# Rework of mixer scratch tiles, forget-gate layout, gate prefetch and filler interleaving in the hybrid layer kernel

A Trainium2 kernel in Tile, reviewed for correctness before it was run.

## The reference

~~~python
import math
import jax, jax.numpy as jnp
from jax import lax
import numpy as np
D_MODEL = 2048
BATCH = 1
SEQ = 512
DEPTH = 1
GLA_HEADS = 4
GLA_DK = 128
GLA_DV = 256
GLA_RANK = 16
GLA_TAU = 16.0
GLA_CHUNK = 64
DIFF_HEADS = 4
DIFF_DQK = 128
DIFF_DV = 2 * DIFF_DQK
Q_BLOCK = 128
D_FF = 5632
CONV_W = 3
EPS = 1e-6
GLA_QK = GLA_HEADS * GLA_DK
GLA_V = GLA_HEADS * GLA_DV
DIFF_QK = DIFF_HEADS * 2 * DIFF_DQK
DIFF_V = DIFF_HEADS * DIFF_DV
MIX_WIDTH = GLA_V + DIFF_V
IN_SPLITS = (GLA_QK, GLA_QK, GLA_V, GLA_V, GLA_RANK, DIFF_QK, DIFF_QK, DIFF_V)
IN_COLS = sum(IN_SPLITS)
kernel_name = 'hybrid_gla_diffattn_convffn'
def rmsnorm(x, g):
    xf = x.astype(jnp.float32)
    y = xf * lax.rsqrt(jnp.mean(xf * xf, axis=-1, keepdims=True) + EPS)
    return (y * g.astype(jnp.float32)).astype(x.dtype)
def gla_chunked(q, k, v, log_a):
    B, S = q.shape[0], q.shape[1]
    n = S // GLA_CHUNK
    def to_chunks(t):
        t = t.astype(jnp.float32).reshape(B, n, GLA_CHUNK, GLA_HEADS, t.shape[-1])
        return jnp.transpose(t, (1, 0, 3, 2, 4))
    qc = to_chunks(q * (GLA_DK ** -0.5))
    kc, vc, ac = to_chunks(k), to_chunks(v), to_chunks(log_a)
    causal = jnp.tril(jnp.ones((GLA_CHUNK, GLA_CHUNK), dtype=bool))
    def step(state, inp):
        qi, ki, vi, ai = inp
        b = jnp.cumsum(ai, axis=2)
        o_inter = jnp.einsum('bhcd,bhde->bhce', qi * jnp.exp(b), state)
        diff = b[:, :, :, None, :] - b[:, :, None, :, :]
        decay = jnp.exp(jnp.where(causal[:, :, None], diff, -jnp.inf))
        scores = jnp.einsum('bhid,bhjd,bhijd->bhij', qi, ki, decay)
        o_intra = jnp.einsum('bhij,bhje->bhie', scores, vi)
        b_last = b[:, :, -1:, :]
        state = (jnp.exp(b_last[:, :, 0, :])[..., None] * state
                 + jnp.einsum('bhcd,bhce->bhde', ki * jnp.exp(b_last - b), vi))
        return state, o_inter + o_intra
    s0 = jnp.zeros((B, GLA_HEADS, GLA_DK, GLA_DV), jnp.float32)
    _, o = lax.scan(step, s0, (qc, kc, vc, ac))
    return jnp.transpose(o, (1, 0, 3, 2, 4)).reshape(B, S, GLA_HEADS, GLA_DV)
def diff_attention(q, k, v, lam):
    B, S = q.shape[0], q.shape[1]
    nb = S // Q_BLOCK
    slopes = jnp.asarray(2.0 ** (-8.0 * np.arange(1, DIFF_HEADS + 1) / DIFF_HEADS), jnp.float32)
    qb = jnp.transpose(q.reshape(B, nb, Q_BLOCK, DIFF_HEADS, 2, DIFF_DQK), (1, 0, 2, 3, 4, 5))
    k_pos = jnp.arange(S, dtype=jnp.int32)
    scale = DIFF_DQK ** -0.5
    def block(args):
        qi, bi = args
        q_pos = bi * Q_BLOCK + jnp.arange(Q_BLOCK, dtype=jnp.int32)
        dist = q_pos[:, None] - k_pos[None, :]
        bias = -slopes[:, None, None] * dist.astype(jnp.float32)
        s = jnp.einsum('bqhcd,bkhcd->bhcqk', qi, k,
                       preferred_element_type=jnp.float32) * scale + bias[None, :, None]
        s = jnp.where(dist >= 0, s, -jnp.inf)
        p = jax.nn.softmax(s, axis=-1)
        a = p[:, :, 0] - lam * p[:, :, 1]
        return jnp.einsum('bhqk,bkhe->bqhe', a, v.astype(jnp.float32))
    o = lax.map(block, (qb, jnp.arange(nb, dtype=jnp.int32)))
    return jnp.transpose(o, (1, 0, 2, 3, 4)).reshape(B, S, DIFF_HEADS, DIFF_DV)
def token_mixer(h, w_in, w_alpha_up, b_alpha, gla_norm, lambda_q1, lambda_k1,
                lambda_q2, lambda_k2, diff_norm, w_o, lambda_init):
    B, S, _ = h.shape
    proj = h @ w_in
    offs = np.cumsum((0,) + IN_SPLITS)
    gq, gk, gv, gg, ga, dq, dk, dv = [proj[..., int(offs[i]):int(offs[i + 1])]
                                      for i in range(len(IN_SPLITS))]
    log_a = jax.nn.log_sigmoid((ga @ w_alpha_up + b_alpha).astype(jnp.float32)) / GLA_TAU
    o_a = gla_chunked(gq.reshape(B, S, GLA_HEADS, GLA_DK), gk.reshape(B, S, GLA_HEADS, GLA_DK),
                      gv.reshape(B, S, GLA_HEADS, GLA_DV), log_a.reshape(B, S, GLA_HEADS, GLA_DK))
    gate = jax.nn.silu(gg.astype(jnp.float32)).reshape(B, S, GLA_HEADS, GLA_DV)
    o_a = (rmsnorm(o_a, gla_norm) * gate).reshape(B, S, GLA_V)
    f32 = jnp.float32
    lam = (jnp.exp(jnp.sum(lambda_q1.astype(f32) * lambda_k1.astype(f32)))
           - jnp.exp(jnp.sum(lambda_q2.astype(f32) * lambda_k2.astype(f32))) + lambda_init)
    o_b = diff_attention(dq.reshape(B, S, DIFF_HEADS, 2, DIFF_DQK),
                         dk.reshape(B, S, DIFF_HEADS, 2, DIFF_DQK),
                         dv.reshape(B, S, DIFF_HEADS, DIFF_DV), lam)
    o_b = (rmsnorm(o_b, diff_norm) * (1.0 - lambda_init)).reshape(B, S, DIFF_V)
    o = jnp.concatenate([o_a, o_b], axis=-1).astype(h.dtype)
    return o @ w_o
def conv_ffn(h, w_ffn_in, conv_w, conv_b, w_ffn_out):
    S = h.shape[1]
    up = h @ w_ffn_in
    a, b = up[..., :D_FF], up[..., D_FF:]
    a_pad = jnp.pad(a, ((0, 0), (CONV_W - 1, 0), (0, 0)))
    a = (conv_w[0] * a_pad[:, 0:S] + conv_w[1] * a_pad[:, 1:S + 1]
         + conv_w[2] * a_pad[:, 2:S + 2] + conv_b)
    return (jax.nn.gelu(a, approximate=True) * b) @ w_ffn_out
def setup_inputs(seed: int = 0) -> dict:
    key = jax.random.key(seed)
    ks = jax.random.split(key, 20)
    nrm = lambda k, shape: jax.random.normal(k, shape, jnp.float32)
    gain = lambda k, n: 1.0 + 0.1 * nrm(k, (DEPTH, n))
    return {
        'x': nrm(ks[0], (BATCH, SEQ, D_MODEL)),
        'attn_pre_norm': gain(ks[1], D_MODEL),
        'w_in': nrm(ks[2], (DEPTH, D_MODEL, IN_COLS)) * D_MODEL ** -0.5,
        'w_alpha_up': nrm(ks[3], (DEPTH, GLA_RANK, GLA_QK)) * GLA_RANK ** -0.5,
        'b_alpha': 0.1 * nrm(ks[4], (DEPTH, GLA_QK)),
        'gla_norm': gain(ks[5], GLA_DV),
        'lambda_q1': 0.1 * nrm(ks[6], (DEPTH, DIFF_DQK)),
        'lambda_k1': 0.1 * nrm(ks[7], (DEPTH, DIFF_DQK)),
        'lambda_q2': 0.1 * nrm(ks[8], (DEPTH, DIFF_DQK)),
        'lambda_k2': 0.1 * nrm(ks[9], (DEPTH, DIFF_DQK)),
        'diff_norm': gain(ks[10], DIFF_DV),
        'w_o': nrm(ks[11], (DEPTH, MIX_WIDTH, D_MODEL)) * MIX_WIDTH ** -0.5,
        'attn_post_norm': gain(ks[12], D_MODEL),
        'ffn_pre_norm': gain(ks[13], D_MODEL),
        'w_ffn_in': nrm(ks[14], (DEPTH, D_MODEL, 2 * D_FF)) * D_MODEL ** -0.5,
        'conv_w': nrm(ks[15], (DEPTH, CONV_W, D_FF)) * CONV_W ** -0.5,
        'conv_b': 0.02 * nrm(ks[16], (DEPTH, D_FF)),
        'w_ffn_out': nrm(ks[17], (DEPTH, D_FF, D_MODEL)) * D_FF ** -0.5,
        'ffn_post_norm': gain(ks[18], D_MODEL),
    }
def reference(x, attn_pre_norm, w_in, w_alpha_up, b_alpha, gla_norm, lambda_q1, lambda_k1,
              lambda_q2, lambda_k2, diff_norm, w_o, attn_post_norm, ffn_pre_norm, w_ffn_in,
              conv_w, conv_b, w_ffn_out, ffn_post_norm):
    for l in range(DEPTH):
        lambda_init = 0.8 - 0.6 * math.exp(-0.3 * l)
        h = rmsnorm(x, attn_pre_norm[l])
        m = token_mixer(h, w_in[l], w_alpha_up[l], b_alpha[l], gla_norm[l], lambda_q1[l],
                        lambda_k1[l], lambda_q2[l], lambda_k2[l], diff_norm[l], w_o[l], lambda_init)
        x = x + rmsnorm(m, attn_post_norm[l])
        h = rmsnorm(x, ffn_pre_norm[l])
        f = conv_ffn(h, w_ffn_in[l], conv_w[l], conv_b[l], w_ffn_out[l])
        x = x + rmsnorm(f, ffn_post_norm[l])
    return x
_drawn_inputs = setup_inputs
def setup_inputs(seed=0):
    import zlib
    import numpy as np
    out = dict(_drawn_inputs(seed))
    spreads = {}
    factors = {'conv_b': 4.942}
    for name, (base, spread) in spreads.items():
        noise = np.random.default_rng([zlib.crc32(name.encode()), seed]).standard_normal(out[name].shape)
        drawn = base * np.exp(spread * noise) if base else spread * noise
        out[name] = __import__('jax').numpy.asarray(drawn.astype(out[name].dtype))
    for name, factor in factors.items():
        out[name] = (out[name] * factor).astype(out[name].dtype)
    return out
~~~

## The kernel before

This version passed the check below.

Parts that the change does not touch are left out, as marked.

~~~python
import math
from contextlib import ExitStack
import concourse.bass as bass
import concourse.tile as tile
from concourse import mybir
from concourse.masks import make_identity
from concourse._compat import with_exitstack
F32 = mybir.dt.float32
F32R = mybir.dt.float32r
U8 = mybir.dt.uint8
AF = mybir.ActivationFunctionType
ALU = mybir.AluOpType
AX = mybir.AxisListType
PSUM = bass.MemoryType.PSUM
P = 128
D = 2048
S = 512
NT = S // P
KT = D // P
EPS = 1e-6
GH, GDK, GDV, RANK = 4, 128, 256, 16
TAU = 16.0
DH, DQK, DDV = 4, 128, 256
DFF = 5632
NF = DFF // P
LAMBDA_INIT = 0.8 - 0.6 * math.exp(0.0)
C_GQ, C_GK, C_GV, C_GG, C_GA, C_DQ, C_DK, C_DV = 0, 512, 1024, 2048, 3072, 3088, 4112, 5136
GR = 1024
LEVELS = [64, 32, 16, 8, 4, 2, 1]
@with_exitstack
def hybrid_layer(ctx: ExitStack, tc: tile.TileContext, x, attn_pre_norm, w_in, w_alpha_up, b_alpha,
# ... lines 32 to 42 left out
    ET = mybir.EngineType
    IN_ORDER = {ET.PE, ET.Activation, ET.DVE, ET.Pool}
# ... lines 45 to 49 left out
    const = ctx.enter_context(tc.tile_pool(name="const", bufs=1))
    small = ctx.enter_context(tc.tile_pool(name="small", bufs=8, side="right"))
    few = ctx.enter_context(tc.tile_pool(name="few", bufs=1, side="right"))
    psm = ctx.enter_context(tc.tile_pool(name="psm", bufs=4, space=PSUM))
    psa = ctx.enter_context(tc.tile_pool(name="psa", bufs=4, space=PSUM))
    ident = few.tile([P, P], F32, name="ident")
    make_identity(nc, ident)
    nhalf = few.tile([P, 4], F32, name="nhalf")
    nc.vector.memset(nhalf, -0.5)
    pad = const.tile([P, 32], F32, name="pad")
    nc.vector.memset(pad, 0.0)
    ah = const.tile([P, NT, KT, P], F32R, name="ah")
    al = const.tile([P, NT, KT, P], F32R, name="al")
    wpool = ctx.enter_context(tc.tile_pool(name="w", bufs=3))
    def bank(pool=None):
        return (pool or psa).tile([P, 512], F32, name="bank", tag="bank")
# ... lines 66 to 81 left out
    def load(src, a, by=None):
        raw = wpool.tile([P, GR], F32, name="raw", tag="raw", bufs=4)
        (by or nc.sync).dma_start(out=raw.rearrange("p (a b) -> p a b", a=a), in_=src)
        return raw
    LEVEL, APART, APART_N = (0, 0), (16, 112), (112, 112)
    RS = GR + P
    place_w = [LEVEL]
    ring = wpool.tile([P, 7 * GR], F32R, name="ring", bufs=1)
# ... lines 90 to 94 left out
    def spare_halves(pool):
        if pool == "rt":
            return [rp.tile([P, GR], F32R, name=n, tag="rt", bufs=4) for n in ("xhi", "xlo")]
# ... lines 98 to 101 left out
        return [pool.tile([P, GR], F32R, name=n, tag=n, bufs=4) for n in ("xhi", "xlo")]
# ... lines 103 to 115 left out
    def rsqrt_mean(ss, n, width=1):
        t = small.tile([P, width], F32, name="ms", tag="ms")
        nc.gpsimd.tensor_scalar(t, ss, 1.0 / n, EPS, ALU.mult, ALU.add)
        r = small.tile([P, width], F32, name="rs", tag="rs")
        nc.gpsimd.tensor_tensor(r, t, nhalf[:, :width], ALU.pow)
        return r
    def split(hi, lo, src):
        act(hi, src, AF.Copy)
        tt(lo, src, hi.bitcast(F32), ALU.subtract)
# ... lines 125 to 153 left out
    def mm_n(banks, t, g, w):
        for k in range(2):
# ... lines 156 to 159 left out
            mm(banks[t], al[:, t, s, :], w[0][:, k, :], start=False, stop=sp)
    def proj_n(w3, col, emit, order=tuple(range(KT)), first=0, banks=None):
        if banks is None:
            banks = [bank(psm) for _ in range(NT)]
        for g in range(first, KT // 2):
            w = granule(w3[:, order[2 * g]:order[2 * g] + 2, col:col + 512], 2)
            for t in range(NT):
                mm_n(banks, t, g, w)
                if g == KT // 2 - 1:
                    emit(t, banks[t])
            step()
    dram = ctx.enter_context(tc.tile_pool(name="dram", bufs=1, space=bass.MemoryType.DRAM))
    boot = ExitStack()
    bp = boot.enter_context(tc.tile_pool(name="boot", bufs=6))
    def big8(name, dt=F32):
        return bp.tile([P, 2048], dt, name=name, tag="big8", bufs=6)
    def first_half(c):
        gb = big8("gb")
        jb = bp.tile([P, 1024], F32, name="jb", tag="jb", bufs=1)
# ... lines 179 to 193 left out
        def square(t):
            ss = small.tile([P, 2], F32, name="ss2", tag="ss2", bufs=4)
            for i in range(2):
                act(jb, xts[t][:, H2[i]], AF.Square, accum_out=ss[:, i:i + 1])
            sm = small.tile([P, 1], F32, name="ss", tag="ss")
# ... lines 199 to 255 left out
    HK = KT // 2
    gvd = [dram.tile([P, NT, 512], F32, name=f"gvd{c}") for c in range(2)]
    dvd = [dram.tile([P, NT, 512], F32, name=f"dvd{c}") for c in range(2)]
    gqd, gkd = ([dram.tile([P, 2, S], F32, name=f"{n}{i}") for i in range(2)] for n in ("gqd", "gkd"))
    dqd, dkd = ([dram.tile([P, 2, S], F32, name=f"{n}{i}") for i in range(DH)] for n in ("dqd", "dkd"))
    bcd = [dram.tile([P, S], F32, name=f"bcd{h}") for h in range(GH)]
    oad = [dram.tile([P, NT, GDV], F32, name=f"oad{h}") for h in range(GH)]
    dstd = [dram.tile([P, 2, S], F32, name=f"dstd{h}") for h in range(DH)]
    ogd = dram.tile([P, NT, 512], F32, name="ogd")
    boot.close()
    mixer = ExitStack()
    sp = mixer.enter_context(tc.tile_pool(name="sums", bufs=1))
    mx = mixer.enter_context(tc.tile_pool(name="mx", bufs=4))
    sums = {n: [sp.tile([P, 2, HK, P], F32R, name=f"in_{n}{v}") for v in "hl"] for n in ("s5", "s2", "s3")}
# ... lines 270 to 272 left out
    def wide(name):
        return mx.tile([P, GR], F32, name=name, tag="rm", bufs=2)
    def block_tile(name):
        return mx.tile([P, 512], F32, name=name, tag="ub", bufs=5)
    def qk_tile(name):
        return mx.tile([P, S], F32, name=name, tag="qk", bufs=4)
    def tmp(name):
        return mx.tile([P, S], F32, name=name, tag="tmp", bufs=4)
    def quarter(name):
        return mx.tile([P, 256], F32, name=name, tag="w1", bufs=3)
    def row_tile(name):
        return mx.tile([P, GDV], F32, name=name, tag="jk", bufs=3)
    masks = mx.tile([P, 7, 4 * 64], U8, name="masks", tag="md", bufs=1)
    for li, hs in enumerate(LEVELS):
        nb = 64 // hs
        m = quarter("m")[:, :64]
        nc.vector.memset(m, 1.0)
        nc.gpsimd.affine_select(m, m, [[-2 * hs, nb], [0, hs]], ALU.is_ge, 0.0, base=0, channel_multiplier=1)
        nc.gpsimd.affine_select(m, m, [[2 * hs, nb], [0, hs]], ALU.is_ge, 0.0, base=hs - 1, channel_multiplier=-1)
        nc.vector.tensor_copy(masks[:, li, :].rearrange("p (c x) -> p c x", c=4),
                              m[:, None, :].to_broadcast([P, 4, 64]))
    gnb = mx.tile([P, GDV], F32, name="gnb", tag="nb", bufs=1)
    bcast_row(gnb, gla_norm[0])
    ts(gnb, gnb, GDK ** -0.5, None, ALU.mult)
    lam = few.tile([P, 1], F32, name="lam")
    lt = tmp("lt").rearrange("p (a d) -> p a d", a=4)
    for i, v in enumerate((lambda_q1, lambda_k1, lambda_q2, lambda_k2)):
        bcast_row(lt[:, i, :], v[0])
    lp = quarter("lp").rearrange("p (a d) -> p a d", a=2)
    ltv = lt.rearrange("p (a b) d -> p a b d", b=2)
    tt(lp, ltv[:, :, 0, :], ltv[:, :, 1, :], ALU.mult)
    ls = small.tile([P, 2], F32, name="ls", tag="ls", bufs=1)
    nc.vector.reduce_sum(ls, lp, axis=AX.X)
    le = small.tile([P, 2], F32, name="le", tag="le", bufs=1)
    act(le, ls, AF.Exp)
    tt(lam, le[:, 0:1], le[:, 1:2], ALU.subtract)
    ts(lam, lam, LAMBDA_INIT, None, ALU.add)
    cols = few.tile([P, 4 + 4 * NF], F32, name="cols")
    rows = tmp("rows")[:NF, :].rearrange("p (a d) -> p a d", a=4)
    ba = quarter("ba")[:4, :P]
    dma(ba, b_alpha[0].rearrange("(h d) -> h d", d=P))
    for i in range(3):
        dma(rows[:, i, :], conv_w[0, i].rearrange("(f d) -> f d", d=P))
    dma(rows[:, 3, :], conv_b[0].rearrange("(f d) -> f d", d=P))
    cb = bank()
    nc.tensor.transpose(cb[:, 0:4], ba, ident[:4, :4])
    for i in range(4):
        nc.tensor.transpose(cb[:, 4 + i * NF:4 + (i + 1) * NF], rows[:, i, :], ident[:NF, :NF])
    nc.vector.tensor_copy(cols, cb[:, :4 + 4 * NF])
    def conv_col(i, f):
        return cols[:, 4 + i * NF + f:4 + i * NF + f + 1]
    s7raw = []
    def flat(name):
        return wide(name).rearrange("p (k c) -> p k c", c=P)
    def in_blocks(i):
        return [[v[:, 2 * r + i, HK * c:HK * (c + 1), :].bitcast(F32) for v in (ah, al)]
                for r in range(2) for c in range(2)]
    s3raw = []
    def first_sums():
        for i in range(2):
            a11, a12, a21, a22 = in_blocks(i)
# ... lines 334 to 336 left out
            tt(q, q, a22[1], ALU.subtract)
            split(sums["s5"][0][:, i], sums["s5"][1][:, i], q)
            yield
            tt(q, q, a11[0], ALU.subtract)
            tt(q, q, a11[1], ALU.subtract)
            split(sums["s2"][0][:, i], sums["s2"][1][:, i], q)
            s3raw.append(q)
            yield
    def last_sums():
        for i, q in enumerate(s3raw):
            a11, a12, a21, a22 = in_blocks(i)
            tt(q, q, a12[0], ALU.add)
            tt(q, q, a12[1], ALU.add)
            split(sums["s3"][0][:, i], sums["s3"][1][:, i], q)
            yield
            r = flat("r")
            tt(r, a11[0], a21[0], ALU.subtract)
            tt(r, r, a11[1], ALU.add)
            tt(r, r, a21[1], ALU.subtract)
            s7raw.append(r)
            yield
    def forget_gate():
        gar = quarter("gar").rearrange("p (k r) -> p k r", r=RANK)
        dma(gar, w_in3[:, :, C_GA:C_GA + RANK])
        gas = mx.tile([P, KT, 80], F32R, name="gas", tag="v", bufs=1)
        nc.gpsimd.memset(gas.bitcast(F32), 0.0)
        split(gas[:, :, 0:RANK], gas[:, :, 64:64 + RANK], gar)
        wup = block_tile("wup")[:80, :]
        nc.gpsimd.memset(wup, 0.0)
        dma(wup[0:RANK, :], w_alpha_up[0])
        dma(wup[64:64 + RANK, :], w_alpha_up[0])
        keep = block_tile("keep")
        nc.gpsimd.memset(keep, 1.0)
        nc.gpsimd.memset(keep.rearrange("p (c x) -> p c x", c=4)[:, :, 0:1], 0.0)
        yield
        gab = bank()
        gav = gab[:80, :].rearrange("p (t c) -> p t c", c=P)
        for k in range(KT):
            mm(gav, gas[:, k, :], ah[:, :, k, :], start=k == 0, stop=False)
            mm(gav, gas[:, k, :], al[:, :, k, :], start=False, stop=k == KT - 1)
        gaT = block_tile("gaT")[:80, :]
        nc.vector.tensor_copy(gaT, gab[:80, :])
        yield
        zs = [wide("za") for _ in range(2)]
        za, bt = [z[:, h * S:(h + 1) * S] for z in zs for h in range(2)], []
        for h in range(GH):
            zb = bank()
            mm(zb, wup[:, h * P:(h + 1) * P], gaT, start=True, stop=True)
            bcol = cols[:, h:h + 1]
            bt.append(tmp("bt"))
            act(za[h], zb, AF.Abs, bias=bcol)
            ts(bt[h], zb, bcol, 0.0, ALU.add, ALU.min)
            if h % 2:
                yield
        for z in zs:
            act(z, z, AF.Exp, scale=-1.0)
        for z in zs:
            act(z, z, AF.Ln, bias=1.0)
        yield
        for h, m in enumerate(za):
            tt(m, bt[h], m, ALU.subtract)
            nc.vector.tensor_tensor_scan(bt[h], keep, m, 0.0, ALU.mult, ALU.add)
            dma(bcd[h], bt[h])
            if h % 2:
                yield
    there = {"gla": 0, "diff": 0}
    def gla_heads():
        got = [None]
        def fetch(h):
            got[0] = [qk_tile(n) for n in ("gq", "gk", "gb")]
            for v, src in zip(got[0], (gqd[h // 2][:, h % 2, :], gkd[h // 2][:, h % 2, :], bcd[h])):
                dma(v, src)
        for h in range(GH):
            while there["gla"] <= h:
                yield
            if got[0] is None:
                fetch(h)
                yield
            yield from gla_head(h, *got[0], got, fetch)
    def gla_head(h, q, k, b, got, fetch):
        e0 = (h % 2) * GDV
        room = mx.tile([P, NT * GDV + 256], F32, name="gvt", tag="v", bufs=1)
        vt, ec = room[:, :NT * GDV].rearrange("p (t e) -> p t e", t=NT), room[:, NT * GDV:NT * GDV + 4]
        dma(vt, gvd[h // 2][:, :, e0:e0 + GDV])
        bc = b.rearrange("p (c x) -> p c x", c=4)
        v = "p (n x) -> p n x"
        sc = mx.tile([P, 4, P], F32, name="sc", tag="qk", bufs=4)
        def prepare(hs):
            nb = S // (2 * hs)
            bv = b.rearrange(v, n=nb)
            ref = bv[:, :, hs - 1:hs].to_broadcast([P, nb, hs])
            d = tmp("d")
            dv = d.rearrange(v, n=nb)
            tt(dv[:, :, :hs], ref, bv[:, :, :hs], ALU.subtract)
            tt(dv[:, :, hs:], bv[:, :, hs:], ref, ALU.subtract)
            act(d, d, AF.Exp, scale=1.0 / TAU)
            qe = quarter("qe")
            tt(qe.rearrange(v, n=nb), dv[:, :, hs:], q.rearrange(v, n=nb)[:, :, hs:], ALU.mult)
            kv = k.rearrange(v, n=nb)
            tt(dv[:, :, :hs], dv[:, :, :hs], kv[:, :, :hs], ALU.mult)
            return d, qe
        def level(li, hs, d, qe):
            nb = S // (2 * hs)
            lb = bank()
            for c in range(4):
                mm(lb[:, c * 64:(c + 1) * 64], d[:, c * P:(c + 1) * P], qe[:, c * 64:(c + 1) * 64],
                   start=True, stop=True)
            scv = sc.rearrange("p c (n x) -> p (c n) x", x=2 * hs)[:, :, hs:]
            nc.vector.copy_predicated(scv, masks[:, li, :].rearrange(v, n=nb),
                                      lb[:, :256].rearrange(v, n=nb))
        sb = bank()
        for c in range(4):
            mm(sb[:, c * P:(c + 1) * P], k[:, c * P:(c + 1) * P], q[:, c * P:(c + 1) * P], start=True, stop=True)
        tt(sc, sb.rearrange("p (c x) -> p c x", c=4), ident[:, None, :].to_broadcast([P, 4, P]), ALU.mult)
        nxt = prepare(LEVELS[0])
        yield
        for li, hs in enumerate(LEVELS):
            cur = nxt
            if li + 1 < len(LEVELS):
                nxt = prepare(LEVELS[li + 1])
            else:
                act(ec, bc[:, :, P - 1], AF.Exp, scale=1.0 / TAU)
                kd = tmp("kd")
                tt(kd.rearrange("p (c x) -> p c x", c=4), bc[:, :, P - 1:P].to_broadcast([P, 4, P]), bc, ALU.subtract)
                act(kd, kd, AF.Exp, scale=1.0 / TAU)
                tt(kd, kd, k, ALU.mult)
                qb = tmp("qb")
                act(qb, b, AF.Exp, scale=1.0 / TAU)
                tt(qb, q, qb, ALU.mult)
            level(li, hs, *cur)
            yield
        kb = bank()
        for c in range(3):
            nc.tensor.transpose(kb[:, c * P:(c + 1) * P], kd[:, c * P:(c + 1) * P], ident)
        kT = tmp("kT")
        act(kT[:, :3 * P], kb[:, :3 * P], AF.Copy)
        got[0] = None
        if h + 1 < there["gla"]:
            fetch(h + 1)
        yield
        st = None
        for c in range(4):
            vc = vt[:, c, :]
            po = bank()
            if c:
                mm(po[:, :GDV], qb[:, c * P:(c + 1) * P], st, start=True, stop=False)
            mm(po[:, :GDV], sc[:, c, :], vc, start=c == 0, stop=True)
            ss = small.tile([P, 1], F32, name="ss", tag="ss")
            jk = row_tile("jk")
            act(jk, po[:, :GDV], AF.Square, accum_out=ss)
            r = rsqrt_mean(ss, GDV * GDK)
            o = row_tile("o")
            stt(o, po[:, :GDV], r, gnb, ALU.mult, ALU.mult)
            dma(oad[h][:, c, :], o)
            if c < 3:
                pk = bank()
                mm(pk[:, :GDV], kT[:, c * P:(c + 1) * P], vc, start=True, stop=True)
                ns = quarter("st")
                if c == 0:
                    nc.vector.tensor_copy(ns, pk[:, :GDV])
                else:
                    stt(ns, st, ec[:, c:c + 1], pk[:, :GDV], ALU.mult, ALU.add)
                st = ns
            yield
    SC = DQK ** -0.5
    def diff_heads():
        dist = mx.tile([P, S], F32, name="dist", tag="md", bufs=1)
        nc.gpsimd.iota(dist, [[-1, S]], base=S - P, channel_multiplier=1, allow_small_or_imprecise_dtypes=True)
        nc.gpsimd.affine_select(dist, dist, [[-1, S]], ALU.is_ge, 1e34, base=S - P, channel_multiplier=1)
        dnb = mx.tile([P, DDV], F32, name="dnb", tag="nb", bufs=1)
# ... lines 507 to 509 left out
        def fetch(h):
            qs[h], ks[h] = ([qk_tile(n) for _ in range(2)] for n in ("dq", "dk"))
            for i in range(2):
                dma(qs[h][i], dqd[h][:, i, :])
                dma(ks[h][i], dkd[h][:, i, :])
        def fetch_v(h):
            vs[h] = mx.tile([P, NT, DDV], F32, name="dvt", tag="v", bufs=1)
            e0 = (h % 2) * DDV
            dma(vs[h], dvd[h // 2][:, :, e0:e0 + DDV])
        def probs(n):
            h, qb = divmod(n, NT)
            q, k = qs[h], ks[h]
            slope = 2.0 ** (-8.0 * (h + 1) / DH)
            nk = (qb + 1) * P
            ps, ls = [], []
            for c in range(2):
                sb = bank()
                mm(sb[:, :nk], q[c][:, qb * P:(qb + 1) * P], k[c][:, :nk], start=True, stop=True)
                s = tmp("s")
                stt(s[:, :nk], dist[:, S - nk:], -slope / SC, sb[:, :nk], ALU.mult, ALU.add)
                mxv = small.tile([P, 1], F32, name="mxv", tag="mxv")
                nc.vector.reduce_max(mxv, s[:, :nk], axis=AX.X)
                nm = small.tile([P, 1], F32, name="nm", tag="nm")
                ts(nm, mxv, -SC, None, ALU.mult)
                l = small.tile([P, 1], F32, name="l", tag="l")
                act(s[:, :nk], s[:, :nk], AF.Exp, bias=nm, scale=SC, accum_out=l)
                r = small.tile([P, 1], F32, name="rl", tag="rl")
                nc.vector.reciprocal(r, l)
                ps.append(s)
                ls.append(r)
            r2 = small.tile([P, 1], F32, name="r2", tag="r2")
            tt(r2, ls[1], lam, ALU.mult)
# ... lines 542 to 544 left out
        def turn(n, p):
            nk = (n % NT + 1) * P
            tb = bank()
            for j in range(nk // P):
                nc.tensor.transpose(tb[:, j * P:(j + 1) * P], p[:, j * P:(j + 1) * P], ident)
            aT = tmp("aT")
            act(aT[:, :nk], tb[:, :nk], AF.Copy)
            return aT
        def values(n, aT):
            h, qb = divmod(n, NT)
            po = bank()
            for j in range(qb + 1):
                mm(po[:, :DDV], aT[:, j * P:(j + 1) * P], vs[h][:, j, :], start=j == 0, stop=j == qb)
            ss = small.tile([P, 1], F32, name="ss", tag="ss")
            jk = row_tile("jk")
# ... lines 560 to 564 left out
        def store(n, on):
            h, qb = divmod(n, NT)
            ob = bank()
            for j in range(2):
                nc.tensor.transpose(ob[:, j * P:(j + 1) * P], on[:, j * P:(j + 1) * P], ident)
            o = row_tile("dst")
            act(o, ob[:, :2 * P], AF.Copy)
            dma(dstd[h][:, :, qb * P:(qb + 1) * P], o.rearrange("p (j c) -> p j c", j=2))
        stages = (store, values, turn)
        held = [None] * 3
        N = DH * NT
        fetch_v(0)
        for i in range(N + 3):
            h = i // NT
            if i < N and i % NT == 0:
                while there["diff"] <= h:
                    yield
                if h not in qs:
                    fetch(h)
                    yield
            for j, f in enumerate(stages):
                n = i - 3 + j
# ... lines 587 to 590 left out
            if i < N:
                held[2] = probs(i)
                if i % NT == 3 and h + 1 < there["diff"]:
                    fetch(h + 1)
                if i % NT == 1 and i > NT:
                    fetch_v(h)
            yield
    NOW = dict(skip_group_check=True)
    def two(v):
        return v.rearrange("p (n x) -> p n x", n=2)
    class InUnit:
        count = 0
        def __init__(self, turned, cols, done):
            self.turned, self.cols, self.done = turned, cols, done
            self.banks = {}
            self.odd = InUnit.count % 2
            InUnit.count += 1
        def block(self, i, j, g):
            return w_in3[:, HK * i + 4 * g:HK * i + 4 * g + 4, self.cols[j]:self.cols[j] + 256]
        def load(self, i, j):
            got = []
            for g in range(2):
                if (i, j) == ((0, 0) if self.odd else (1, 0)):
                    got.append(wide("wt"))
                    dma(got[g].rearrange("p (a b) -> p a b", a=4), self.block(i, j, g))
                else:
                    got.append(load(self.block(i, j, g), 4))
            return got
        def more(self, raws, i, j):
            for g in range(2):
                nc.gpsimd.dma_start(out=raws[g].rearrange("p (a b) -> p a b", a=4),
                                    in_=self.block(i, j, g), accum_op=ALU.add)
        def run(self, seg, op, raws):
            first = seg in ("x0", "z0", "x1")
            c = "x" if seg == "x1" else "z" if seg[0] == "z" else "y"
            b = self.banks[c] = bank(psm) if first else self.banks[c]
            sh, sl = sums[op]
            for g in range(2):
                place_w[0] = APART if self.turned else APART_N
                wh, wl = granule(None, 4, raws[g])
                for n in range(2):
                    o = b[:, 256 * n:256 * (n + 1)]
                    for k in range(4):
                        kk = 4 * g + k
                        st, sp_ = first and kk == 0 and n == 0, kk == HK - 1
                        if self.turned:
                            o2 = o.rearrange("p (t c) -> p t c", c=P)
                            ch, cl = (w[:, k, n * P:(n + 1) * P] for w in (wh, wl))
                            mm(o2, ch, sh[:, :, kk, :], start=st, stop=False, **NOW)
                            mm(o2, ch, sl[:, :, kk, :], start=False, stop=False, **NOW)
                            mm(o2, cl, sh[:, :, kk, :], start=False, stop=sp_, **NOW)
                        else:
                            mm(o, sh[:, n, kk, :], wh[:, k, :], start=st, stop=False, **NOW)
                            mm(o, sl[:, n, kk, :], wh[:, k, :], start=False, stop=False, **NOW)
                            mm(o, sh[:, n, kk, :], wl[:, k, :], start=False, stop=sp_, **NOW)
                place_w[0] = LEVEL
                step()
        def x0(self):
            self.t = self.load(0, 0)
            self.run("x0", "a11", self.t)
            self.more(self.t, 0, 1)
            self.p1 = block_tile("p1")
            act(self.p1, self.banks["y"], AF.Copy)
        def z0(self):
            self.run("z0", "s5", self.t)
            self.u11 = block_tile("u11")
            act(self.u11, self.banks["z"], AF.Copy)
        def y0(self):
# ... lines 659 to 662 left out
            self.more(self.t, 1, 0)
            self.u10 = block_tile("u10")
            act(self.u10, self.banks["y"], AF.Copy)
        def z1(self):
            self.run("z1", "s3", self.b22)
            self.more(self.b22, 0, 1)
            tt(self.u10, self.banks["z"], self.u10, ALU.subtract)
            self.done(1, 0, self.u10)
        def x1(self):
            b21 = self.load(1, 0)
            self.run("x1", "a12", b21)
            tt(self.p1, self.banks["x"], self.p1, ALU.add)
            self.done(0, 0, self.p1)
        def y1(self):
            self.run("y1", "s7", self.b22)
            tt(self.u11, self.u11, self.banks["y"], ALU.subtract)
            self.done(1, 1, self.u11)
        def y2(self):
            self.run("y2", "a22", self.t)
            u01 = block_tile("u01")
            act(u01, self.banks["y"], AF.Copy)
            self.done(0, 1, u01)
    def rows_unit(col, dst):
        def done(j, i, u):
            dma(dst[:, 2 * i:2 * i + 2, 256 * j:256 * (j + 1)], two(u))
        return InUnit(False, (col, col + 256), done)
    def pair_unit(c0, c1, d0, d1):
        def done(j, i, u):
            dma((d0, d1)[j][:, :, 256 * i:256 * (i + 1)], two(u))
        return InUnit(True, (c0, c1), done)
    kept_u = {}
    def gate_unit(c):
        def done(j, i, u):
            op, sg = tmp("op"), tmp("sg")
            dma(two(op), oad[2 * c + j][:, 2 * i:2 * i + 2, :])
            act(sg, u, AF.Sigmoid)
            tt(u, u, sg, ALU.mult)
            tt(u, u, op, ALU.mult)
            if c == 0:
                dma(ogd[:, 2 * i:2 * i + 2, 256 * j:256 * (j + 1)], two(u))
            else:
                kept_u[j, i] = u
        return InUnit(False, (C_GG + 512 * c, C_GG + 512 * c + 256), done)
    def turn_block(c, j, i, u):
        b = bank()
        for t in range(2):
            for n in range(2):
                nc.tensor.transpose(b[:, 256 * t + P * n:256 * t + P * (n + 1)],
                                    u[:, 256 * t + P * n:256 * t + P * (n + 1)], ident)
        s = 8 + 4 * c + 2 * j
        split(*(v[:, 2 * i:2 * i + 2, s:s + 2, :] for v in (ah, al)),
              b.rearrange("p (t n c) -> p t n c", t=2, n=2))
    def turn_gate(i):
        for j in range(2):
            u = qk_tile("ogt")
            dma(two(u), ogd[:, 2 * i:2 * i + 2, 256 * j:256 * (j + 1)])
            turn_block(0, j, i, u)
            turn_block(1, j, i, kept_u.pop((j, i)))
    def place_diff(i):
        for h in range(DH):
            u = qk_tile("dt")
            dma(two(u), dstd[h][:, :, 256 * i:256 * (i + 1)])
            split(*(v[:, 2 * i:2 * i + 2, 2 * h:2 * h + 2, :].rearrange("p t n c -> p n t c") for v in (ah, al)),
                  u.rearrange("p (n t c) -> p n t c", n=2, t=2))
    def gv_out(t, b):
        u = block_tile("gv")
        act(u, b, AF.Copy)
        dma(gvd[0][:, t, :], u)
    def plain_out(d):
        def emit(n, b):
            u = block_tile("qk0")
            act(u, b, AF.Copy)
            dma(d[0][:, n, :], u)
# ... lines 736 to 738 left out
    for g in range(2):
        units.append(rows_unit(C_DV + 512 * g, dvd[g]))
        for h in (2 * g, 2 * g + 1):
            after[len(units)] = ("diff", h + 1)
            units.append(pair_unit(C_DQ + 256 * h, C_DK + 256 * h, dqd[h], dkd[h]))
    units += [gate_unit(0), gate_unit(1)]
    fill.extend((forget_gate(), first_sums(), last_sums()))
    pace[0] = 1.6
    proj_n(w_in3, C_GV, gv_out, first=4, banks=banks)
    proj_t(w_in3, C_GQ, plain_out(gqd))
    banks = [bank(psm) for _ in range(2)]
    for g in range(KT // 4):
        if g == 2:
            drain()
# ... lines 753 to 758 left out
    there["gla"] = 2
    fill.extend((gla_heads(), diff_heads()))
    units[0].z0()
    for i, r in enumerate(s7raw):
        split(sums["s7"][0][:, i], sums["s7"][1][:, i], r)
    for i, u in enumerate(units):
        u.y0()
        u.z1()
        pace[0] = 0.65
        if i < len(units) - 1:
            u.x1()
            u.y1()
            units[i + 1].x0()
            u.y2()
            if i in after:
                there[after[i][0]] = after[i][1]
            units[i + 1].z0()
        else:
            assert not fill
            place_diff(0)
            u.x1()
            turn_gate(0)
            u.y1()
            place_diff(1)
            u.y2()
            turn_gate(1)
    mixer.close()
    x1d = [dram.tile([P, D], F32, name=f"x1d{t}") for t in range(NT)]
    wo = ExitStack()
    wp = wo.enter_context(tc.tile_pool(name="wo", bufs=1))
    m = [wp.tile([P, D], F32, name=f"m{t}") for t in range(NT)]
    g1 = wp.tile([P, D], F32, name="g1")
    g2 = wp.tile([P, D], F32, name="g2")
    bcast_row(g1, attn_post_norm[0])
    bcast_row(g2, ffn_pre_norm[0])
    ssm = [few.tile([P, 4], F32, name=f"ssm{t}") for t in range(NT)]
    def evac_m(c, t, b):
        sl = slice(512 * c, 512 * (c + 1))
        act(m[t][:, sl], b, AF.Square, accum_out=ssm[t][:, c:c + 1])
        tt(m[t][:, sl], b, g1[:, sl], ALU.mult)
    order = [(s + 8) % 16 for s in range(KT)]
    for c in range(3):
        proj_n(w_o3, 512 * c, lambda t, b, c=c: evac_m(c, t, b), order)
    def to_ffn():
# ... lines 803 to 809 left out
        def evac(t):
            xr[t] = wp.tile([P, D], F32, name="xr", tag="xr", bufs=2)
            dma(xr[t], x2[t * P:(t + 1) * P, :])
            evac_m(3, t, banks[t])
            ss = small.tile([P, 1], F32, name="ss", tag="ss")
            nc.vector.reduce_sum(ss, ssm[t], axis=AX.X)
            rs[t] = rsqrt_mean(ss, D)
        def residual(t):
            stt(m[t], m[t], rs[t], xr[t], ALU.mult, ALU.add)
            dma(x1d[t], m[t])
        def square(t):
            ss = small.tile([P, 1], F32, name="ss", tag="ss")
# ... lines 822 to 893 left out
    NG = NF // 4
    rp = ctx.enter_context(tc.tile_pool(name="rp", bufs=4))
    fp = ctx.enter_context(tc.tile_pool(name="fp", bufs=2))
    ud0 = dram.tile([P, 4, S], F32, name="ud0")
    SN = ("a11", "a12", "a22", "s5", "s2", "s7", "s3")
    sd = [{n: dram.tile([P, 2, S], F32, name=f"sd{c}{n}") for n in SN} for c in range(NG // 2)]
    def small_tile(name, dt=F32):
        return fp.tile([P, GR], dt, name=name, tag="t4", bufs=6)
    def large_tile(name, dt=F32):
        return fp.tile([P, D], dt, name=name, tag="t8", bufs=6)
# ... lines 904 to 969 left out
    def load_t(src, a):
        raw = rp.tile([P, GR], F32, name="rt", tag="rt", bufs=4)
# ... lines 972 to 975 left out
    class Unit:
        def __init__(self, a, block, prods, chain, out):
            self.a, self.block, self.prods, self.chain, self.out = a, block, prods, chain, out
            self.banks = {}
# ... lines 980 to 992 left out
        def x0(self):
            self.t = [load_t(self.block(0, 0, g), self.a) for g in range(2)]
            self.run("x0", "a11", self.t)
            self.more(self.t, 1)
        def z0(self, held=False):
            if not held:
                self.out("x0", self.banks["x"])
            self.run("z0", "s5", self.t)
            self.out("z0", self.banks["z"])
        def y0(self):
# ... lines 1003 to 1006 left out
            self.out("y0", self.banks["y"])
        def z1(self):
            self.run("z1", "s3", self.b22)
            self.more(self.b22, 1)
            self.out("z1", self.banks["z"])
        def x1(self):
            self.b21 = [load(self.block(1, 0, g), self.a) for g in range(2)]
            self.run("x1", "a12", self.b21)
            self.out("x1", self.banks["x"])
        def y1(self):
            self.run("y1", "s7", self.b22)
            self.out("y1", self.banks["y"])
            for g in range(2):
                tt(self.t[g], self.t[g], self.b21[g], ALU.add)
        def y2(self):
            self.run("y2", "a22", self.t)
            self.out("y2", self.banks["y"])
    NOW = dict(skip_group_check=True)
# ... lines 1025 to 1036 left out
    def up_unit(gi, br):
        col0 = DFF * br + 512 * gi
        T = [slice(0, 256), slice(256, 512)]
# ... lines 1040 to 1044 left out
        def out(seg, b):
            v = b.rearrange("p (n t) -> p n t", n=2)
            if seg == "x0":
                st["p1"] = fp.tile([P, 2, 256], F32, name="p1", tag="p1", bufs=2)
# ... lines 1049 to 1085 left out
    def token_sums(gi, u0, u1):
        c, i = (gi - 1) // 2, (gi - 1) % 2
        T = [slice(0, 256), slice(256, 512)]
# ... lines 1089 to 1092 left out
        def add(n, x, y, op):
            def go():
                t = made[n] = fp.tile([P, 2, 256], F32, name=n, tag="sum", bufs=2)
# ... lines 1096 to 1104 left out
    def piece(v, t, h):
        return v[:, t, HK * h:HK * (h + 1), :].rearrange("p k c -> p (k c)")
    def prepare(c, n):
        raw = small_tile("st")
        dma(raw, sd[c][n].rearrange("p g x -> p (g x)"))
# ... lines 1110 to 1119 left out
    def into(dst, b, sign, first):
        if first:
            act(dst, b, AF.Copy, scale=float(sign))
        else:
            tt(dst, dst, b, ALU.add if sign > 0 else ALU.subtract)
    def down_unit(c, cb):
        def block(i, j, g):
            gi = 2 * c + 1 + g
# ... lines 1128 to 1159 left out
    ssf = [few.tile([P, 4], F32, name=f"ssf{t}") for t in range(NT)]
    downs = [down_unit(c, cb) for c in range(NG // 2) for cb in range(2)]
    SOURCE = {"x0": ("a11", "t"), "z0": ("s5", "t"), "y0": ("s2", "t"), "z1": ("s3", "b22"), "x1": ("a12", "b21"),
# ... lines 1163 to 1306 left out
    def square(t, c):
        sl = slice(512 * c, 512 * (c + 1))
        jk = fp.tile([P, 2, 256], F32, name="jk6", tag="p1", bufs=2).rearrange("p n t -> p (n t)")
# ... lines 1310 to 1313 left out
    def last_group(gi, us):
# ... lines 1315 to 1323 left out
        for t in range(NT):
            dma(x1[t], x1d[t])
        def finish(t, *ps, last=None):
            for i in ps:
                sl = slice(512 * i, 512 * (i + 1))
# ... lines 1329 to 1335 left out
        with tc.manual_schedule(engines=IN_ORDER):
            end = small_tile("end")[:, :512]
            for t in range(NT):
# ... lines 1339 to 1355 left out
                ss = small.tile([P, 1], F32, name="ss", tag="ss")
# ... lines 1357 to 1368 left out
_INS = ['x', 'attn_pre_norm', 'w_in', 'w_alpha_up', 'b_alpha', 'gla_norm', 'lambda_q1', 'lambda_k1',
        'lambda_q2', 'lambda_k2', 'diff_norm', 'w_o', 'attn_post_norm', 'ffn_pre_norm', 'w_ffn_in',
        'conv_w', 'conv_b', 'w_ffn_out', 'ffn_post_norm']
_OUTS = [((1, 512, 2048), 'float32')]
def kernel(**inputs):
# ... lines 1374 to 1380 left out
    for name in _INS:
        a = _np.ascontiguousarray(inputs[name])
        arrays[f"in_{name}_dram"] = a
        args.append(nc.dram_tensor(f"in_{name}_dram", a.shape, _mybir.dt.from_np(a.dtype), kind="ExternalInput").ap())
    for i, (shape, dtype) in enumerate(_OUTS):
        dt = _mybir.dt.from_np(_np.dtype(dtype))
        args.append(nc.dram_tensor(f"out_{i}_dram", shape, dt, kind="ExternalOutput").ap())
# ... lines 1388 to 1393 left out
~~~

## The change

The change drops the separate 256-column scratch tag and enlarges the 512-column `tmp` tag, packing the level operands and the GLA state as alternating halves of one `tmp` tile. The forget gate is narrowed from 80 to 48 rows and its activations move to `qk` tiles, so it can be interleaved with the token sums, which use the `rm` tiles. The output gate fetches its GLA rows before the matmuls of a segment instead of after them. It also needs one scratch tile fewer, because it multiplies by the fetched rows before taking the sigmoid in place.

~~~diff
--- before.py
+++ after.py
@@ -276,17 +276,15 @@
         return mx.tile([P, 512], F32, name=name, tag="ub", bufs=5)
     def qk_tile(name):
         return mx.tile([P, S], F32, name=name, tag="qk", bufs=4)
     def tmp(name):
-        return mx.tile([P, S], F32, name=name, tag="tmp", bufs=4)
-    def quarter(name):
-        return mx.tile([P, 256], F32, name=name, tag="w1", bufs=3)
+        return mx.tile([P, S], F32, name=name, tag="tmp", bufs=6)
     def row_tile(name):
         return mx.tile([P, GDV], F32, name=name, tag="jk", bufs=3)
     masks = mx.tile([P, 7, 4 * 64], U8, name="masks", tag="md", bufs=1)
     for li, hs in enumerate(LEVELS):
         nb = 64 // hs
-        m = quarter("m")[:, :64]
+        m = tmp("m")[:, :64]
         nc.vector.memset(m, 1.0)
         nc.gpsimd.affine_select(m, m, [[-2 * hs, nb], [0, hs]], ALU.is_ge, 0.0, base=0, channel_multiplier=1)
         nc.gpsimd.affine_select(m, m, [[2 * hs, nb], [0, hs]], ALU.is_ge, 0.0, base=hs - 1, channel_multiplier=-1)
         nc.vector.tensor_copy(masks[:, li, :].rearrange("p (c x) -> p c x", c=4),
@@ -297,29 +295,30 @@
     lam = few.tile([P, 1], F32, name="lam")
     lt = tmp("lt").rearrange("p (a d) -> p a d", a=4)
     for i, v in enumerate((lambda_q1, lambda_k1, lambda_q2, lambda_k2)):
         bcast_row(lt[:, i, :], v[0])
-    lp = quarter("lp").rearrange("p (a d) -> p a d", a=2)
+    lp = tmp("lp")[:, :256].rearrange("p (a d) -> p a d", a=2)
     ltv = lt.rearrange("p (a b) d -> p a b d", b=2)
     tt(lp, ltv[:, :, 0, :], ltv[:, :, 1, :], ALU.mult)
     ls = small.tile([P, 2], F32, name="ls", tag="ls", bufs=1)
     nc.vector.reduce_sum(ls, lp, axis=AX.X)
     le = small.tile([P, 2], F32, name="le", tag="le", bufs=1)
     act(le, ls, AF.Exp)
     tt(lam, le[:, 0:1], le[:, 1:2], ALU.subtract)
     ts(lam, lam, LAMBDA_INIT, None, ALU.add)
-    cols = few.tile([P, 4 + 4 * NF], F32, name="cols")
+    cols = few.tile([P, 8 + 4 * NF], F32, name="cols")
+    ec = cols[:, 4 + 4 * NF:]
     rows = tmp("rows")[:NF, :].rearrange("p (a d) -> p a d", a=4)
-    ba = quarter("ba")[:4, :P]
+    ba = tmp("ba")[:4, :P]
     dma(ba, b_alpha[0].rearrange("(h d) -> h d", d=P))
     for i in range(3):
         dma(rows[:, i, :], conv_w[0, i].rearrange("(f d) -> f d", d=P))
     dma(rows[:, 3, :], conv_b[0].rearrange("(f d) -> f d", d=P))
     cb = bank()
     nc.tensor.transpose(cb[:, 0:4], ba, ident[:4, :4])
     for i in range(4):
         nc.tensor.transpose(cb[:, 4 + i * NF:4 + (i + 1) * NF], rows[:, i, :], ident[:NF, :NF])
-    nc.vector.tensor_copy(cols, cb[:, :4 + 4 * NF])
+    nc.vector.tensor_copy(cols[:, :4 + 4 * NF], cb[:, :4 + 4 * NF])
     def conv_col(i, f):
         return cols[:, 4 + i * NF + f:4 + i * NF + f + 1]
     s7raw = []
     def flat(name):
@@ -355,43 +354,44 @@
             tt(r, r, a21[1], ALU.subtract)
             s7raw.append(r)
             yield
     def forget_gate():
-        gar = quarter("gar").rearrange("p (k r) -> p k r", r=RANK)
+        gar = tmp("gar")[:, :KT * RANK].rearrange("p (k r) -> p k r", r=RANK)
         dma(gar, w_in3[:, :, C_GA:C_GA + RANK])
-        gas = mx.tile([P, KT, 80], F32R, name="gas", tag="v", bufs=1)
+        gas = mx.tile([P, KT, 48], F32R, name="gas", tag="v", bufs=1)
         nc.gpsimd.memset(gas.bitcast(F32), 0.0)
-        split(gas[:, :, 0:RANK], gas[:, :, 64:64 + RANK], gar)
-        wup = block_tile("wup")[:80, :]
+        split(gas[:, :, 0:RANK], gas[:, :, 32:32 + RANK], gar)
+        wup = block_tile("wup")[:48, :]
         nc.gpsimd.memset(wup, 0.0)
         dma(wup[0:RANK, :], w_alpha_up[0])
-        dma(wup[64:64 + RANK, :], w_alpha_up[0])
+        dma(wup[32:32 + RANK, :], w_alpha_up[0])
         keep = block_tile("keep")
         nc.gpsimd.memset(keep, 1.0)
         nc.gpsimd.memset(keep.rearrange("p (c x) -> p c x", c=4)[:, :, 0:1], 0.0)
         yield
         gab = bank()
-        gav = gab[:80, :].rearrange("p (t c) -> p t c", c=P)
+        gav = gab[:48, :].rearrange("p (t c) -> p t c", c=P)
         for k in range(KT):
             mm(gav, gas[:, k, :], ah[:, :, k, :], start=k == 0, stop=False)
             mm(gav, gas[:, k, :], al[:, :, k, :], start=False, stop=k == KT - 1)
-        gaT = block_tile("gaT")[:80, :]
-        nc.vector.tensor_copy(gaT, gab[:80, :])
+        gaT = block_tile("gaT")[:48, :]
+        nc.vector.tensor_copy(gaT, gab[:48, :])
         yield
-        zs = [wide("za") for _ in range(2)]
-        za, bt = [z[:, h * S:(h + 1) * S] for z in zs for h in range(2)], []
+        za, bt = [], []
         for h in range(GH):
             zb = bank()
             mm(zb, wup[:, h * P:(h + 1) * P], gaT, start=True, stop=True)
             bcol = cols[:, h:h + 1]
+            za.append(qk_tile("za"))
             bt.append(tmp("bt"))
             act(za[h], zb, AF.Abs, bias=bcol)
             ts(bt[h], zb, bcol, 0.0, ALU.add, ALU.min)
             if h % 2:
                 yield
-        for z in zs:
+        for z in za:
             act(z, z, AF.Exp, scale=-1.0)
-        for z in zs:
+        yield
+        for z in za:
             act(z, z, AF.Ln, bias=1.0)
         yield
         for h, m in enumerate(za):
             tt(m, bt[h], m, ALU.subtract)
@@ -414,24 +414,24 @@
                 yield
             yield from gla_head(h, *got[0], got, fetch)
     def gla_head(h, q, k, b, got, fetch):
         e0 = (h % 2) * GDV
-        room = mx.tile([P, NT * GDV + 256], F32, name="gvt", tag="v", bufs=1)
-        vt, ec = room[:, :NT * GDV].rearrange("p (t e) -> p t e", t=NT), room[:, NT * GDV:NT * GDV + 4]
+        vt = mx.tile([P, NT, GDV], F32, name="gvt", tag="v", bufs=1)
         dma(vt, gvd[h // 2][:, :, e0:e0 + GDV])
         bc = b.rearrange("p (c x) -> p c x", c=4)
         v = "p (n x) -> p n x"
         sc = mx.tile([P, 4, P], F32, name="sc", tag="qk", bufs=4)
-        def prepare(hs):
+        pairs = [tmp("qe"), None]
+        def prepare(li, hs):
             nb = S // (2 * hs)
             bv = b.rearrange(v, n=nb)
             ref = bv[:, :, hs - 1:hs].to_broadcast([P, nb, hs])
             d = tmp("d")
             dv = d.rearrange(v, n=nb)
             tt(dv[:, :, :hs], ref, bv[:, :, :hs], ALU.subtract)
             tt(dv[:, :, hs:], bv[:, :, hs:], ref, ALU.subtract)
             act(d, d, AF.Exp, scale=1.0 / TAU)
-            qe = quarter("qe")
+            qe = pairs[0][:, 256 * (li % 2):256 * (li % 2 + 1)]
             tt(qe.rearrange(v, n=nb), dv[:, :, hs:], q.rearrange(v, n=nb)[:, :, hs:], ALU.mult)
             kv = k.rearrange(v, n=nb)
             tt(dv[:, :, :hs], dv[:, :, :hs], kv[:, :, :hs], ALU.mult)
             return d, qe
@@ -447,14 +447,14 @@
         sb = bank()
         for c in range(4):
             mm(sb[:, c * P:(c + 1) * P], k[:, c * P:(c + 1) * P], q[:, c * P:(c + 1) * P], start=True, stop=True)
         tt(sc, sb.rearrange("p (c x) -> p c x", c=4), ident[:, None, :].to_broadcast([P, 4, P]), ALU.mult)
-        nxt = prepare(LEVELS[0])
+        nxt = prepare(0, LEVELS[0])
         yield
         for li, hs in enumerate(LEVELS):
             cur = nxt
             if li + 1 < len(LEVELS):
-                nxt = prepare(LEVELS[li + 1])
+                nxt = prepare(li + 1, LEVELS[li + 1])
             else:
                 act(ec, bc[:, :, P - 1], AF.Exp, scale=1.0 / TAU)
                 kd = tmp("kd")
                 tt(kd.rearrange("p (c x) -> p c x", c=4), bc[:, :, P - 1:P].to_broadcast([P, 4, P]), bc, ALU.subtract)
@@ -473,9 +473,9 @@
         got[0] = None
         if h + 1 < there["gla"]:
             fetch(h + 1)
         yield
-        st = None
+        st, pairs[1] = None, tmp("st")
         for c in range(4):
             vc = vt[:, c, :]
             po = bank()
             if c:
@@ -490,9 +490,9 @@
             dma(oad[h][:, c, :], o)
             if c < 3:
                 pk = bank()
                 mm(pk[:, :GDV], kT[:, c * P:(c + 1) * P], vc, start=True, stop=True)
-                ns = quarter("st")
+                ns = pairs[1][:, 256 * (c % 2):256 * (c % 2 + 1)]
                 if c == 0:
                     nc.vector.tensor_copy(ns, pk[:, :GDV])
                 else:
                     stt(ns, st, ec[:, c:c + 1], pk[:, :GDV], ALU.mult, ALU.add)
@@ -568,9 +568,9 @@
             for j in range(2):
                 nc.tensor.transpose(ob[:, j * P:(j + 1) * P], on[:, j * P:(j + 1) * P], ident)
             o = row_tile("dst")
             act(o, ob[:, :2 * P], AF.Copy)
-            dma(dstd[h][:, :, qb * P:(qb + 1) * P], o.rearrange("p (j c) -> p j c", j=2))
+            nc.scalar.dma_start(out=dstd[h][:, :, qb * P:(qb + 1) * P], in_=o.rearrange("p (j c) -> p j c", j=2))
         stages = (store, values, turn)
         held = [None] * 3
         N = DH * NT
         fetch_v(0)
@@ -599,10 +599,10 @@
     def two(v):
         return v.rearrange("p (n x) -> p n x", n=2)
     class InUnit:
         count = 0
-        def __init__(self, turned, cols, done):
-            self.turned, self.cols, self.done = turned, cols, done
+        def __init__(self, turned, cols, done, before=None):
+            self.turned, self.cols, self.done, self.before = turned, cols, done, before
             self.banks = {}
             self.odd = InUnit.count % 2
             InUnit.count += 1
         def block(self, i, j, g):
@@ -620,8 +620,11 @@
             for g in range(2):
                 nc.gpsimd.dma_start(out=raws[g].rearrange("p (a b) -> p a b", a=4),
                                     in_=self.block(i, j, g), accum_op=ALU.add)
         def run(self, seg, op, raws):
+            last = {"z1": (1, 0), "x1": (0, 0), "y1": (1, 1), "y2": (0, 1)}
+            if self.before and seg in last:
+                self.before(*last[seg])
             first = seg in ("x0", "z0", "x1")
             c = "x" if seg == "x1" else "z" if seg[0] == "z" else "y"
             b = self.banks[c] = bank(psm) if first else self.banks[c]
             sh, sl = sums[op]
@@ -691,19 +694,22 @@
             dma((d0, d1)[j][:, :, 256 * i:256 * (i + 1)], two(u))
         return InUnit(True, (c0, c1), done)
     kept_u = {}
     def gate_unit(c):
+        heads = {}
+        def before(j, i):
+            op = heads[j, i] = tmp("op")
+            dma(two(op), oad[2 * c + j][:, 2 * i:2 * i + 2, :])
         def done(j, i, u):
-            op, sg = tmp("op"), tmp("sg")
-            dma(two(op), oad[2 * c + j][:, 2 * i:2 * i + 2, :])
-            act(sg, u, AF.Sigmoid)
-            tt(u, u, sg, ALU.mult)
+            op = heads.pop((j, i))
+            tt(op, op, u, ALU.mult)
+            act(u, u, AF.Sigmoid)
             tt(u, u, op, ALU.mult)
             if c == 0:
                 dma(ogd[:, 2 * i:2 * i + 2, 256 * j:256 * (j + 1)], two(u))
             else:
                 kept_u[j, i] = u
-        return InUnit(False, (C_GG + 512 * c, C_GG + 512 * c + 256), done)
+        return InUnit(False, (C_GG + 512 * c, C_GG + 512 * c + 256), done, before)
     def turn_block(c, j, i, u):
         b = bank()
         for t in range(2):
             for n in range(2):
@@ -741,9 +747,22 @@
         for h in (2 * g, 2 * g + 1):
             after[len(units)] = ("diff", h + 1)
             units.append(pair_unit(C_DQ + 256 * h, C_DK + 256 * h, dqd[h], dkd[h]))
     units += [gate_unit(0), gate_unit(1)]
-    fill.extend((forget_gate(), first_sums(), last_sums()))
+    def in_turn(*gens):
+        gens = list(gens)
+        while gens:
+            for g in list(gens):
+                try:
+                    next(g)
+                except StopIteration:
+                    gens.remove(g)
+                    continue
+                yield
+    def token_sums_in():
+        yield from first_sums()
+        yield from last_sums()
+    fill.append(in_turn(forget_gate(), token_sums_in()))
     pace[0] = 1.6
     proj_n(w_in3, C_GV, gv_out, first=4, banks=banks)
     proj_t(w_in3, C_GQ, plain_out(gqd))
     banks = [bank(psm) for _ in range(2)]
~~~

## The check

The check is the build for the chip, then a run in the instruction-level simulator with its race detector on. The run must end, and the outputs must be finite and agree with the reference within bounds. The ways it can end:

A. it passes
B. a data race: two accesses to the same memory (SBUF, PSUM or DRAM) that nothing orders, a PSUM bank conflict among them
C. a semaphore race: a wait that different increments can meet, or an increment or clear that is not ordered with a wait and can change what the wait sees
D. deadlock or hang: instructions wait on each other for ever, whether the build finds the cycle, the simulator stops, or the run times out
E. NaN or inf turns up in an output or on the way
F. wrong values: finite, but they differ from the reference by more than the check allows
G. a read of memory that was never written or still holds another tile's data, or an access out of bounds
H. the build refuses the kernel: no space, an operand or instruction that the hardware rules do not allow, or a check of the builder such as low-precision accumulation
I. the chip stops the program with an error

## The review, before the run

**SBUF space.** In `mx`, `tmp` grows by two tiles of 2 KiB per partition, which is +4 KiB. Tag `w1` disappears, which is −3 KiB. Tag `v` falls from 1280 to 1024 floats, which is −1 KiB, and `gas` at 16×48 = 768 floats fits inside it. The net is zero. `cols` goes from 720 to 736 bytes, and both take 736 when padded to 32 bytes.

**Order of the fillers.** The old list `(forget_gate(), first_sums(), last_sums())` only works if `step()` runs the first generator to its end, since `last_sums` enumerates `s3raw`. The single-buffer tags `v`, `md` and `nb`, shared by GLA and diff, require the same. `in_turn` now alternates the forget gate with `token_sums_in`, which keeps `last_sums` behind `first_sums`. The visible token-sum code takes tiles only from `rm`: two `q`, then two `r`, each after the last use of a `q`. The forget gate no longer uses `rm`, so the two cannot hold each other's slots. `drain()` comes before `there["gla"] = 2`, so `bcd` is complete before it is fetched.

**Slots of `qk` and `ub`.** Four `za` fill the four `qk` slots exactly, and nothing visible takes `qk` in that phase. `wup`, `keep` and `gaT` hold three of five `ub` slots as before.

**Slots of `tmp` (6).**
- The forget gate holds four `bt`; `gar` ends at its `split`.
- A GLA head peaks at the last level with `d`, the `qe` pair, `kd` and `qb`, which is 4. Later `qb`, `kT` and the `st` pair make 3.
- Diff peaks at about 4. A prefetched `op` adds one, because each `done` pops its tile before the next `before` runs. That makes 5.

**Halves of the pair tiles.** `prepare(li + 1)` writes half (li+1)%2 while `level(li)` reads half li%2. The next write of that half is traced after `level(li)`, so Tile orders it. The state alternates 0, 1, 0. At c=2 the write to half 0 follows the c=1 matmul and `stt` that read it. At c=3 the matmul reads half 0, the newest state.

**Shared `ec`.** All heads now write `cols[:, 4 + 4 * NF:]`. A head's `ec` is read by `stt` at c=1 and 2, before the next head's `act(ec, ...)` in program order, so Tile orders that reuse. `conv_col` never reaches these four columns, and `tensor_copy` is restricted to the first 180.

**Prefetch of `oad`.** This gets the least trust on ordering, because the read moves two steps earlier and must be traced after GLA's writes. GLA needs about 54 yields. The first units give about 15 by the end of unit 1, assuming the omitted lines add two units. After that, 14 steps at 0.65 give about 9 per unit, so GLA ends around unit 5 or 6. The gate units come last. The map `{"z1": (1, 0), "x1": (0, 0), "y1": (1, 1), "y2": (0, 1)}` matches the four `done` calls.

**Gate numerics.** `op*u`, then `sigmoid(u)`, then their product, is the old product in another order.

**Forget gate at 48 rows.** Hi weights are at 0:16 and lo at 32:48, and `wup` is duplicated at the same rows. Both tiles are zeroed first, so rows 16:32 contribute exact zeros. PSUM is written and read on 48 partitions only. The float32r matmul with 48 output rows and the K=48 matmul both start at partition 0. A builder rule on narrow float32r outputs is the one thing not closed by visible code. The Trainium skill's PSUM page mentions only that float32r forces the full column group, which does not forbid it.

**Store of `dstd` on the ACT queue.** It follows `act(o, ...)` on the same engine, and Tile supplies the completion wait. `place_diff` reads through the tracked DRAM tile. The shapes on both sides are [P, 2, 128].

**Leftover names.** Every visible use of `quarter` is replaced; an omitted use would fail the build.

Chances: A 87%, B 2%, C 1%, D 3%, E 1%, F 2%, G 1%, H 3%, I 0%.

Forecast: A.

## The result

The version passed the check. It also gave the right result on a Trainium2 chip.

## Which parts matter

Each of these was run through the same check:

- the change without its part at lines 280 to 301 (from `return mx.tile([P, S], F32, name=name, tag="tmp", bufs=4)`) of the kernel before: passed the check
- the change without its part at lines 377 to 419 (from `gaT = block_tile("gaT")[:80, :]`) of the kernel before: was refused by the build ("AssertionError: matmul contraction dimension (K) mismatch: lhsT has 48, rhs has 80 /   line 170, in proj_n: step() /   line 74, in step: next(fill[0])")

## Why

**Forget gate, 80 to 48 rows.** The contraction length is set in two places, `wup = block_tile("wup")[:48, :]` and `gaT = block_tile("gaT")[:48, :]`, and both must move together.
- The run with the part at lines 377 to 419 left out kept `gaT` at 80 rows. The build refused it: "matmul contraction dimension (K) mismatch: lhsT has 48, rhs has 80".
- In `gas` the hi weights sit at columns 0:16 and the lo weights at 32:48, and `wup` holds `w_alpha_up[0]` at both of those row ranges. Rows 16:32 are harmless because `nc.gpsimd.memset(gas.bitcast(F32), 0.0)` and `nc.gpsimd.memset(wup, 0.0)` precede the partial writes. Without the first memset, the matmul would read bytes of `gas` that nothing wrote (not run).

**Interleaving forget gate and token sums.** The traceback line "next(fill[0])" shows that `step()` advances the first generator, so the old list ran in sequence.
- `in_turn` now alternates them. `yield from first_sums()` before `yield from last_sums()` keeps `s3raw` filled before it is enumerated.
- What keeps the two off each other's slots is `za.append(qk_tile("za"))`. Suppose `za` had stayed in the two-slot `rm` tag, and each `q` comes from `flat`. The first `q` is written on the first trip of the token sums, the first pair of `za` on the third trip of the forget gate, and the second `q` right after it. That `q` would wait for slots whose holders are last used later in the code, which can deadlock unless that later work is moved ahead of it (not run).

**Slots of `tmp`.** The run with lines 280 to 301 left out kept `bufs=4`, while `qe`, `st`, `gar`, `ba` and the prefetched `op` already used the tag. It passed. In that run `m` and `lp` stayed in `w1`. Four slots are therefore enough for the other uses in this check, and raising the tag to six is not what makes the version correct. By count, a GLA head needs four at its last level: `d`, the `qe` pair, `kd` and `qb`.

**Halves of the pair tiles.** `nxt = prepare(li + 1, LEVELS[li + 1])` stands before `level(li, hs, *cur)`. Two `qe` are live at once, and `256 * (li % 2)` keeps them apart. A fixed half would overwrite `qe` before its matmuls, properly ordered and wrong in value (not run). The state halves `256 * (c % 2)` alternate in the same way, and `stt` reads the old half while it writes the other.

**Shared `ec`.** All heads write the same four columns of `cols`. The `act(ec, ...)` of one head follows the last `stt` of the head before it in the code, so Tile orders the reuse. The copy into `cols` is cut to `[:, :4 + 4 * NF]`, and `conv_col` stays within those columns.

**Early fetch of `oad`.** `before` must be traced after the GLA writes to that block.
- GLA stands before diff in `fill`, and `step()` takes the first. Diff then needs at least 19 yields (`N + 3`), and `assert not fill` must hold after the last gate unit's `z1`.
- From the first gate unit's `z1` to that point there are eight segments of two steps, 16 steps. If `pace[0] = 0.65` means filler calls per step, that is about ten, fewer than 19. On that reading GLA had finished before the first early fetch.
- `heads.pop((j, i))` would raise a KeyError on a wrong key (not run).

**Gate in place.** `tt(op, op, u, ALU.mult)` precedes `act(u, u, AF.Sigmoid)`. The other order would multiply by the sigmoid twice (not run).

**Not settled.** No run isolates `in_turn`, the prefetch, the shared `ec` or the DMA moved to `nc.scalar`. The meaning of `pace` and the code at lines 334 to 336 are not printed. No run shows a time.

## On a chip

For this version the question is answered: it gave the right result on a Trainium2 chip. The Trainium skill's PSUM page says the accumulate bits persist from earlier kernels, and by the code the forget gate's groups start with `start=k == 0` or `start=True`, while `InUnit.run` starts a bank once, at `first and kk == 0 and n == 0`.

## The review in hindsight

The forecast was right. The deciding steps were checking that both operands of the gate matmul shrink to the same 48 rows with zeroed gaps, and seeing that "The forget gate no longer uses `rm`, so the two cannot hold each other's slots." The refused run confirms the first as a real dependency. The second was not run on its own.

Two steps were looser than they looked, and one doubt was left open.
- The slot budget counts diff "at about 4" plus one `op`, "That makes 5", and rests on six slots. The run with four slots passed. A peak above the slot count may do no more than make a writer wait; the case to look for is a holder whose last use comes after that writer in code order. That was the question to put to each holder.
- For `oad`, the review estimated yields on the basis "assuming the omitted lines add two units". A tighter argument was in the printed code: `assert not fill` after the last `z1`, with diff's 19 yields still to come after GLA. It still needs the meaning of `pace`.
- The remaining doubt about float32r matmuls with 48 output rows was marked as open, which was fair. The build and the chip run closed it.

## What to carry to other kernels

When a change narrows a packed operand, follow the new row count through every tile that meets it in a matmul: the run that left `gaT` at 80 rows was refused for exactly that. When a change alters a slot count, ask whether the rest needs it: here the code passed with four `tmp` slots, with only `m` and `lp` still in `w1`.
